# A change to a kernel

A Trainium2 kernel in Tile. Each change is traced through the code before it is run; then its result is given, and at the end why.

## The inputs

From the reference program:

~~~python
D_MODEL = 1024
BATCH = 1
SEQ = 512
DEPTH = 1
HEAD_DIM = 64
N_HEADS_DSA = 8
N_HEADS_MOBA = 8
N_IDX_HEADS = 4
IDX_DIM = 64
DSA_TOPK = 256
MOBA_BLOCK = 256
MOBA_TOPK = 3
N_BUCKETS = 32
MAX_DISTANCE = 128
D_FF = 2816
Q_BLOCK = 128
MOBA_Q_CHUNK = 32
EPS = 1e-6
W_DSA = N_HEADS_DSA * HEAD_DIM
W_MOBA = N_HEADS_MOBA * HEAD_DIM
W_IDX_Q = N_IDX_HEADS * IDX_DIM
SPLIT_SIZES = (W_DSA, W_DSA, W_DSA, W_MOBA, W_MOBA, W_MOBA, W_IDX_Q, IDX_DIM, N_IDX_HEADS, 2 * D_MODEL)
SPLIT_POINTS = tuple(int(v) for v in np.cumsum(SPLIT_SIZES)[:-1])
D_IN = int(sum(SPLIT_SIZES))
kernel_name = 'hybrid_dsa_moba_gated_macaron'
_drawn_inputs = setup_inputs
def setup_inputs(seed: int = 0) -> dict:
    key = jax.random.key(seed)
    ks = jax.random.split(key, 20)
    f32 = jnp.float32
    L = DEPTH
    def dense(k, shape):
        return jax.random.normal(k, shape, f32) * (shape[-2] ** -0.5)
    def gain(k, shape):
        return 1.0 + 0.02 * jax.random.normal(k, shape, f32)
    return {
        'x': jax.random.normal(ks[0], (BATCH, SEQ, D_MODEL), f32),
        'ffn1_norm': gain(ks[1], (L, D_MODEL)),
        'ffn1_w_gu': dense(ks[2], (L, D_MODEL, 2 * D_FF)),
        'ffn1_w_down': dense(ks[3], (L, D_FF, D_MODEL)),
        'mix_norm': gain(ks[4], (L, D_MODEL)),
        'w_in': dense(ks[5], (L, D_MODEL, D_IN)),
        'b_gate': 0.1 * jax.random.normal(ks[6], (L, 2 * D_MODEL), f32),
        'q_norm_dsa': gain(ks[7], (L, HEAD_DIM)),
        'k_norm_dsa': gain(ks[8], (L, HEAD_DIM)),
        'q_norm_moba': gain(ks[9], (L, HEAD_DIM)),
        'k_norm_moba': gain(ks[10], (L, HEAD_DIM)),
        'w_branch_dsa': dense(ks[11], (L, W_DSA, D_MODEL)),
        'w_branch_moba': dense(ks[12], (L, W_MOBA, D_MODEL)),
        'w_out': dense(ks[13], (L, D_MODEL, D_MODEL)),
        'ffn2_norm': gain(ks[14], (L, D_MODEL)),
        'ffn2_w_gu': dense(ks[15], (L, D_MODEL, 2 * D_FF)),
        'ffn2_w_down': dense(ks[16], (L, D_FF, D_MODEL)),
        'rel_bias': 0.1 * jax.random.normal(ks[17], (N_BUCKETS, N_HEADS_DSA + N_HEADS_MOBA), f32),
    }
def setup_inputs(seed=0):
    import zlib
    import numpy as np
    out = dict(_drawn_inputs(seed))
    spreads = {}
    factors = {'ffn1_norm': 4.873,
     'mix_norm': 5.413,
     'b_gate': 8.0,
     'q_norm_dsa': 8.0,
     'k_norm_dsa': 8.0,
     'q_norm_moba': 8.0,
     'k_norm_moba': 8.0,
     'ffn2_norm': 7.302,
     'rel_bias': 5.91}
    for name, (base, spread) in spreads.items():
        noise = np.random.default_rng([zlib.crc32(name.encode()), seed]).standard_normal(out[name].shape)
        drawn = base * np.exp(spread * noise) if base else spread * noise
        out[name] = __import__('jax').numpy.asarray(drawn.astype(out[name].dtype))
    for name, factor in factors.items():
        out[name] = (out[name] * factor).astype(out[name].dtype)
    return out
~~~

## The kernel

This version passes the check below.

~~~python
import math
from contextlib import ExitStack
import numpy as np
import concourse.bass as bass
import concourse.tile as tile
from concourse import mybir
from concourse._compat import with_exitstack
from concourse.masks import make_identity
F32 = mybir.dt.float32
F32R = mybir.dt.float32r
AF = mybir.ActivationFunctionType
ALU = mybir.AluOpType
P = 128
S = 512
D = 1024
F = 2816
DH = 64
NB = 32
TOPK = 128
EPS = 1e-6
BIG = 1e30
NQ = S // P
KD = D // P
C_QA, C_KA, C_VA, C_QB, C_KB, C_VB, C_QI, C_KI, C_G = 0, 512, 1024, 1536, 2048, 2560, 3072, 3328, 3396
NOSYNC = mybir.DependencyInfo(mybir.DependencyClass.NoSync, mybir.DependencyReason.DATA)
def f32(ap):
    return ap.bitcast(F32)
@with_exitstack
def block_kernel(ctx, tc, x, n1, wgu1, wd1, nmix, w_in, b_gate, qn_a, kn_a, qn_b, kn_b,
                 wb_a, wb_b, w_out, n2, wgu2, wd2, rel_bias, onehot, out):
    nc = tc.nc
    def pool(name, bufs=1, **kw):
        return ctx.enter_context(tc.tile_pool(name=name, bufs=bufs, **kw))
    cp = pool("const")
    sb = pool("sb")
    ps = pool("ps", space=bass.MemoryType.PSUM)
    dr = pool("dr", space=bass.MemoryType.DRAM)
    uid = [0]
    group = {"kind": None, "ops": [], "load": None}
    def table_op(kind, *a, **k):
        def after(prior, make):
            op = make()
            for x in prior:
                tc.add_manual_dep(op.ins, x.ins.name, NOSYNC, reason="table set")
            return op
        if group["kind"] != kind:
            prior, group["kind"], group["ops"], group["load"] = group["ops"][-16:], kind, [], None
            group["load"] = after(prior, lambda: nc.scalar.preload_act_table_set(kind))
        op = after([group["load"]], lambda: nc.scalar.activation(*a, **k))
        group["ops"].append(op)
        return op
    def sigmoid(*a, **k):
        table_op("sigmoid_and_others", *a, AF.Sigmoid, **k)
    def log_exp(out, src, fn, **k):
        table_op("natural_log_exp_and_others", out, src, fn, **k)
    ctx.enter_context(tc.manual_schedule(engines={mybir.EngineType.PE}))
    def T(tag, bufs, shape=(P, S), dt=F32, p=sb):
        uid[0] += 1
        return p.tile(list(shape), dt, tag=tag, name=f"{tag}{uid[0]}", bufs=bufs)
    def tmp(dt=F32):
        return T("tmp", 7, (P, S), dt)
    def lt():
        return T("lt", 4)
    def mmps():
        return T("mm", 3, p=ps)
    def sps():
        return T("s", 2, p=ps)
    def tps():
        return T("pt", 2, p=ps)
    def wunit(src, nk, c0, n, eng=nc.gpsimd):
        raw, hi, lo = (T(t, 3, (P, 1024), dt)[:, : nk * n].rearrange("p (k c) -> p k c", k=nk)
                       for t, dt in (("raw", F32), ("whi", F32R), ("wlo", F32R)))
        nc.sync.dma_start(raw, src[:, c0:c0 + n].rearrange("(k p) c -> p k c", p=P))
        nc.scalar.activation(hi, raw, AF.Copy)
        eng.tensor_sub(lo, raw, f32(hi))
        return hi, lo
    def mm3(pt, wh, wl, xh, xl, start, stop):
        nc.tensor.matmul(pt, wh, xh, start=start, stop=False)
        nc.tensor.matmul(pt, wh, xl, start=False, stop=False)
        nc.tensor.matmul(pt, wl, xh, start=False, stop=stop)
    def run(gen):
        for _ in gen:
            pass
    def together(gens, before=lambda k: None):
        for k, _ in enumerate(zip(*gens)):
            before(k)
        for g in gens:
            run(g)
    def mmk(pt, w, xs):
        wh, wl = w
        n = wh.shape[1]
        for k in range(n):
            mm3(pt, wh[:, k, :], wl[:, k, :], xs[k][0], xs[k][1], k == 0, k == n - 1)
            yield
    def split(tag, bufs, src, shape=(P, S)):
        hi = T(tag, bufs, shape, F32R)
        lo = T(tag, bufs, shape, F32R)
        nc.scalar.activation(hi, src, AF.Copy)
        nc.vector.tensor_sub(lo, src, f32(hi))
        return hi, lo
    ident = cp.tile([P, P], F32, name="ident")
    make_identity(nc, ident)
    onesd = cp.tile([P, P], F32, name="onesd")
    nc.gpsimd.memset(onesd, 1.0 / D)
    bd = cp.tile([P, P], F32R, name="bd")
    nc.gpsimd.memset(f32(bd), 0.0)
    nc.gpsimd.memset(f32(bd)[0:DH, 0:DH], 1.0 / DH)
    nc.gpsimd.memset(f32(bd)[DH:P, DH:P], 1.0 / DH)
    idle = lt()
    nc.vector.memset(idle, 0.0)
    warm = T("o", 1, p=ps)
    for _ in range(10):
        nc.tensor.matmul(warm[:, 0:S // 4], idle[:, 0:P], idle[:, 0:S // 4], start=True, stop=True)
    G_N1, G_MIX, G_N2, G_BG, G_QA, G_KA, G_QB, G_KB = 0, 8, 16, 24, 40, 41, 42, 43
    grow = cp.tile([8, P], F32, name="grow")
    nc.sync.dma_start(grow, n1[0].rearrange("(k p) -> k p", p=P))
    xn = []
    def load_x(c):
        xn.append(T("a", 16).rearrange("p (t c) -> p t c", t=NQ))
        nc.sync.dma_start(xn[c], x[:, c * P:(c + 1) * P].rearrange("(t p) c -> p t c", p=P))
    gT = cp.tile([P, 44], F32, name="gT")
    gp = tps()
    nc.tensor.transpose(gp[:, 0:8], grow, ident[0:8, 0:8])
    nc.vector.tensor_copy(gT[:, 0:8], gp[:, 0:8])
    epst = cp.tile([P, 1], F32, name="epst")
    nc.gpsimd.memset(epst, EPS)
    gqk = cp.tile([P, 4], F32, name="gqk")
    grow2 = cp.tile([36, P], F32, name="grow2")
    def load_gains():
        for r, a, n in ((G_MIX, nmix, 8), (G_N2, n2, 8), (G_BG, b_gate, 16)):
            nc.sync.dma_start(grow2[r - 8:r - 8 + n, :], a[0].rearrange("(k p) -> k p", p=P))
        for r, a in ((G_QA, qn_a), (G_KA, kn_a), (G_QB, qn_b), (G_KB, kn_b)):
            for e in range(2):
                nc.sync.dma_start(grow2[r - 8:r - 7, e * DH:(e + 1) * DH], a[0:1, :])
    def turn_gains():
        gp = tps()
        nc.tensor.transpose(gp[:, 0:36], grow2, ident[0:36, 0:36])
        nc.vector.tensor_copy(gT[:, 8:44], gp[:, 0:36])
        for i, f in enumerate((0.0625, -0.5, 0.0625, -0.5)):
            nc.vector.tensor_scalar(gqk[:, i:i + 1], gT[:, G_QA + i:G_QA + i + 1], f, None, op0=ALU.mult)
    def blocks(a):
        return a.rearrange("p (t c) -> p t c", c=P)
    def rev(a):
        o = a[:, P - 1:P]
        return bass.AP(o.tensor, o.offset, [list(o.ap[0]), [P, NQ], [-1, P]])
    def gcol(i):
        return gT[:, i:i + 1]
    h = [cp.tile([P, S], F32, name=f"h{c}") for c in range(KD)]
    def scaled(c, g0, src):
        xh = T("x", 16, (P, S), F32R)
        xl = T("x", 16, (P, S), F32R)
        g = gcol(g0 + c)
        nc.scalar.activation(xh, src, AF.Copy, scale=g)
        nc.vector.scalar_tensor_tensor(xl, src, g, f32(xh), op0=ALU.mult, op1=ALU.subtract)
        return xh, xl
    def squares(c, ssum):
        if c == 0:
            nc.scalar.activation(ssum, h[c], AF.Square)
        else:
            sq = tmp()
            nc.scalar.activation(sq, h[c], AF.Square)
            nc.vector.tensor_add(ssum, ssum, sq)
    def norm_tile(c, g0, ssum):
        x2 = scaled(c, g0, h[c])
        squares(c, ssum)
        return x2
    def rsqrt_parts(v):
        y, b = tmp(), tmp()
        log_exp(y, v, AF.Ln, bias=epst)
        log_exp(y, y, AF.Exp, scale=-0.5)
        nc.vector.scalar_tensor_tensor(b, v, EPS, y, op0=ALU.add, op1=ALU.mult)
        nc.vector.tensor_mul(b, b, y)
        return y, b
    def norm_r(ssum):
        p = tps()
        nc.tensor.matmul(p, onesd, ssum, start=True, stop=True)
        y, b = rsqrt_parts(p)
        r = T("R", 1)
        nc.vector.tensor_scalar(y, y, -0.5, None, op0=ALU.mult)
        nc.vector.scalar_tensor_tensor(r, b, -3.0, y, op0=ALU.add, op1=ALU.mult)
        return r
    PARTS = ((0, 8), (8, 8), (16, 6))
    def ffn(xs, norm, wgu, wd, after, eng, prep, before):
        tiles = []
        def start(f, eng=nc.gpsimd):
            if f < F // P:
                for pt, c0 in ((mmps(), f * P), (sps(), F + f * P)):
                    tiles.append((pt, mmk(pt, wunit(wgu, KD, c0, P, eng), xs)))
        start(0, eng)
        prep()
        together([t[1] for t in tiles], before)
        start(1)
        next(tiles[2][1])
        r = norm()
        for f0, nf in PARTS:
            acts = []
            for f in range(f0, f0 + nf):
                if f > 1:
                    start(f)
                if f in hooks:
                    hooks.pop(f)()
                (pg, gg), (pu, gu) = tiles.pop(0), tiles.pop(0)
                run(gg)
                run(gu)
                g1, s, u1 = tmp(), tmp(), tmp()
                nc.vector.tensor_mul(g1, pg, r)
                sigmoid(s, g1)
                nc.vector.tensor_mul(u1, pu, r)
                nc.vector.tensor_mul(g1, g1, s)
                nc.vector.tensor_mul(u1, g1, u1)
                acts.append(split("a", 16, u1))
            last = f0 + nf == F // P
            for c in range(KD):
                pd = mmps()
                run(mmk(pd, wunit(wd[f0 * P:(f0 + nf) * P], nf, c * P, P), acts))
                nc.vector.scalar_tensor_tensor(h[c], pd, 0.5, h[c], op0=ALU.mult, op1=ALU.add)
                if last:
                    after(c)
    xs1 = []
    ss1 = T("os", 1)
    def turn_x(c):
        if c < KD:
            p = tps()
            for t in range(NQ):
                nc.tensor.transpose(p[:, t * P:(t + 1) * P], xn[c][:, t, :], ident)
            xs1.append(scaled(c, G_N1, p))
            nc.scalar.activation(h[c], p, AF.Copy)
    load_x(0)
    def prep1():
        for c in range(1, KD):
            load_x(c)
        turn_x(0)
        turn_x(1)
    def norm1():
        for c in range(KD):
            squares(c, ss1)
        return norm_r(ss1)
    tab = cp.tile([NB + 1, 16], F32, name="tab")
    nc.gpsimd.memset(tab, BIG)
    fd = dr.tile([16, 640], F32, name="fd")
    ohs = []
    def load_tables():
        nc.sync.dma_start(tab[0:NB, :], rel_bias)
        for i in range(2):
            ohs.append(tmp()[0:NB + 1, 0:320])
            nc.sync.dma_start(ohs[i], onehot[:, i * 320:(i + 1) * 320])
        nc.scalar.activation(tab[0:NB, :], tab[0:NB, :], AF.Copy, scale=-1.0)
    def make_tables():
        for i in range(2):
            p = tps()
            nc.tensor.matmul(p[0:16, 0:320], tab, ohs[i], start=True, stop=True)
            frev = tmp()[0:16, 0:320]
            nc.vector.tensor_copy(frev, p[0:16, 0:320])
            nc.sync.dma_start(fd[:, i * 320:(i + 1) * 320], frev)
    hooks = {3: load_gains, 5: turn_gains, 8: load_tables, 10: make_tables}
    def bias_tile(hd):
        t = T("bias", 2)
        f0 = fd[hd:hd + 1, 0:S]
        nc.sync.dma_start(t, bass.AP(f0.tensor, f0.offset, [[1, P], [1, S]]))
        return t
    us = []
    ss2 = T("os", 1)
    ffn(xs1, norm1, wgu1, wd1, lambda c: us.append(norm_tile(c, G_MIX, ss2)), nc.vector, prep1, lambda k: turn_x(k + 2))
    steps = [0]
    late = []
    def later(n, fn):
        late.append((steps[0] + n, fn))
    def tick():
        steps[0] += 1
        for x in [x for x in late if x[0] <= steps[0]]:
            late.remove(x)
            x[1]()
    def flush():
        while late:
            late.pop(0)[1]()
    def unit(src, nk, c0, xs, post):
        p = mmps()
        for _ in mmk(p, wunit(src, nk, c0, P), xs):
            tick()
            yield
        post(p)
    def proj(c0, post):
        return unit(w_in, KD, c0, us, post)
    def ki_post(p):
        kx = tmp()
        nc.vector.tensor_mul(kx, p, r2)
        for e in range(2):
            nc.scalar.activation(ki[0][e * DH:(e + 1) * DH, :], kx[0:DH, :], AF.Copy)
        for e in range(2):
            nc.vector.tensor_sub(ki[1][e * DH:(e + 1) * DH, :], kx[0:DH, :], f32(ki[0])[0:DH, :])
        wx = tmp()
        nc.scalar.activation(blocks(wx)[DH:DH + 4], rev(kx)[DH:DH + 4], AF.Copy, scale=0.5)
        def tok():
            p = tps()
            for t in range(NQ):
                nc.tensor.transpose(p[:, t * 4:(t + 1) * 4], wx[DH:DH + 4, t * P:(t + 1) * P],
                                    ident[DH:DH + 4, DH:DH + 4])
            nc.vector.tensor_copy(wtok.rearrange("p t c -> p (t c)"), p[:, 0:16])
        later(9, tok)
    def qi_post(p):
        qx = tmp()
        nc.vector.tensor_mul(blocks(qx), rev(p), rev(r2))
        qi.append(split("a", 16, qx))
    def qk_post(p, gain, flip, dst):
        q1 = tmp()
        nc.vector.tensor_mul(q1, p, r2)
        sq = tmp()
        sh, sl = tmp(F32R), tmp(F32R)
        nc.scalar.activation(sh, q1, AF.Square)
        nc.gpsimd.tensor_mul(sq, q1, q1)
        nc.gpsimd.tensor_sub(sl, sq, f32(sh))
        def norm():
            p2 = mmps()
            nc.tensor.matmul(p2, bd, sh, start=True, stop=False)
            nc.tensor.matmul(p2, bd, sl, start=False, stop=True)
            y, b = rsqrt_parts(p2)
            nc.vector.scalar_tensor_tensor(b, b, -3.0, y, op0=ALU.add, op1=ALU.mult)
            if flip:
                nc.vector.tensor_mul(blocks(y), rev(q1), rev(b))
            else:
                nc.vector.tensor_mul(y, q1, b)
            hi, lo = T("qkv", 8, (P, S), F32R), T("qkv", 8, (P, S), F32R)
            nc.scalar.activation(hi, y, AF.Copy, scale=gain)
            nc.vector.scalar_tensor_tensor(lo, y, gain, f32(hi), op0=ALU.mult, op1=ALU.subtract)
            dst.extend([hi, lo])
        later(9, norm)
    def v_post(p, dst):
        vx = tmp()
        nc.vector.tensor_mul(vx, p, r2)
        def turn():
            pt = tps()
            for t in range(NQ):
                nc.tensor.transpose(pt[:, t * P:(t + 1) * P], vx[:, t * P:(t + 1) * P], ident)
            v = T("v", 2, (P, NQ, 2, 2, DH), F32R)
            src = pt.rearrange("p (t e d) -> p t e d", t=NQ, e=2)
            nc.scalar.activation(v[:, :, :, 0, :], src, AF.Copy)
            nc.vector.tensor_sub(v[:, :, :, 1, :], src, f32(v)[:, :, :, 0, :])
            dst.append(v.rearrange("p t e s d -> p t e (s d)"))
        later(6, turn)
    def qkv(br, pr):
        q, k, v = [], [], []
        c0 = (C_QA, C_QB)[br] + pr * P
        g = 2 * br
        return (q, k, v), [proj(c0, lambda p: qk_post(p, gqk[:, g:g + 1], True, q)),
                           proj(c0 + 512, lambda p: qk_post(p, gqk[:, g + 1:g + 2], False, k)),
                           proj(c0 + 1024, lambda p: v_post(p, v))]
    ki = [T("a", 16, (P, S), F32R) for _ in range(2)]
    qi = []
    wtok = cp.tile([P, NQ, 4], F32, name="wtok")
    WOFF = (0, 0, 256, 640)
    work = cp.tile([P, 1152], F32, name="work")
    def score(qt, hd):
        W = P * (qt + 1)
        acc = work[:, WOFF[qt]:WOFF[qt] + W]
        b = slice((hd % 2) * DH, (hd % 2) * DH + DH)
        qh, ql = (a[b, qt * P:(qt + 1) * P] for a in qi[hd // 2])
        p = sps()
        mm3(p[:, 0:W], qh, ql, ki[0][b, 0:W], ki[1][b, 0:W], True, True)
        rl = tmp()
        nc.scalar.activation(rl[:, 0:W], p[:, 0:W], AF.Relu, scale=0.125)
        wc = wtok[:, qt, hd:hd + 1]
        if hd == 0:
            nc.vector.tensor_scalar(acc, rl[:, 0:W], wc, None, op0=ALU.mult)
        else:
            nc.vector.scalar_tensor_tensor(acc, rl[:, 0:W], wc, acc, op0=ALU.mult, op1=ALU.add)
        if hd == 3:
            dg = acc[:, qt * P:W]
            nc.gpsimd.affine_select(out=dg, in_=dg, pattern=[[-1, P]], compare_op=ALU.is_ge, fill=-3e38,
                                    base=P - 1, channel_multiplier=-1)
    def topk(qt):
        W = P * (qt + 1)
        acc = work[:, WOFF[qt]:WOFF[qt] + W]
        for _ in range(TOPK // 8):
            m8 = T("m8", 4, (P, 8))
            nc.vector.max(out=m8, in_=acc)
            nc.vector.match_replace(out=acc, in_to_replace=m8, in_values=acc, imm_value=-2e38)
        nc.vector.tensor_scalar(acc, acc, -2e38, BIG, op0=ALU.not_equal, op1=ALU.mult)
    PTW = 1664
    pts = [[cp.tile([P, PTW], F32R, name=f"pt{i}{j}") for j in range(2)] for i in range(2)]
    for i in range(2):
        for j in range(2):
            nc.gpsimd.memset(f32(pts[i][j])[:, 1408:1536], 0.0)
    def attention(br, pairs, outs, extra):
        sel = br == 0
        bias, prob, tms, osum = {}, {}, {}, {}
        def table(hd):
            if hd < 8:
                bias[hd] = bias_tile(br * 8 + hd)
        def masks(i):
            if sel and i < 32 and i % 4:
                hd, qt = divmod(i, 4)
                W = P * (qt + 1)
                m = T("TM", 2)
                nc.gpsimd.tensor_add(m[:, 0:W], bias[hd][:, S - W:S], work[:, WOFF[qt]:WOFF[qt] + W])
                tms[i] = m[:, 0:W]
        def logits(i):
            if i >= 32:
                return
            hd, qt = divmod(i, 4)
            if qt == 0:
                table(hd + 1)
            e = hd % 2
            b = slice(e * DH, e * DH + DH)
            q, k, _ = pairs[hd // 2]
            W = P * (qt + 1)
            N = max(W, 256)
            p = sps()
            mm3(p[:, 0:N], q[0][b, qt * P:(qt + 1) * P], q[1][b, qt * P:(qt + 1) * P],
                k[0][b, 0:N], k[1][b, 0:N], True, True)
            masks(i + 1)
            pe = lt()
            st = T("st", 8, (P, 4))
            nc.vector.tensor_tensor_reduce(out=pe[:, 0:W], in0=p[:, 0:W],
                                           in1=tms.pop(i) if i in tms else bias[hd][:, S - W:S],
                                           scale=1.0, scalar=3e38, op0=ALU.add, op1=ALU.min, accum_out=st[:, 0:1])
            log_exp(pe[:, 0:W], pe[:, 0:W], AF.Exp, bias=st[:, 0:1], scale=-1.0, accum_out=st[:, 1:2])
            nc.vector.reciprocal(st[:, 2:3], st[:, 1:2])
            nc.vector.tensor_scalar(pe[:, 0:W], pe[:, 0:W], st[:, 2:3], None, op0=ALU.mult)
            prob[i] = pe
        def turn(i):
            hd, qt = divmod(i, 4)
            pe = prob.pop(i)
            pp = tps()
            for kt in range(qt + 1):
                nc.tensor.transpose(pp[:, kt * P:(kt + 1) * P], pe[:, kt * P:(kt + 1) * P], ident)
            def dst(a):
                o = a[:, qt * P + P - 1:qt * P + P]
                return bass.AP(o.tensor, o.offset, [list(o.ap[0]), [384, qt + 1], [-1, P]])
            src = pp[:, 0:(qt + 1) * P].rearrange("p (k c) -> p k c", c=P)
            pth, ptl = pts[hd % 2]
            nc.scalar.activation(dst(pth), src, AF.Copy)
            nc.vector.tensor_sub(dst(ptl), src, dst(f32(pth)))
        def values(hd):
            e = hd % 2
            v = pairs[hd // 2][2][0]
            pth, ptl = pts[hd % 2]
            po = T("o", 1, p=ps)
            for kt in range(NQ):
                q0 = min(kt, 2) * P
                c = 384 * kt + q0
                nc.tensor.matmul(po[:, q0:S], v[:, kt, e, :], pth[:, c:c + S - q0], start=kt == 0, stop=False)
                nc.tensor.matmul(po[:, q0:S], v[:, kt, e, :], ptl[:, c:c + S - q0], start=False, stop=kt == NQ - 1)
            if e == 0:
                osum[0] = T("os", 1)
            ot = lt()
            nc.scalar.activation(ot[0:DH, :], po[DH:P, :], AF.Copy)
            nc.vector.tensor_add(osum[0][e * DH:(e + 1) * DH, :], po[0:DH, :], ot[0:DH, :])
            if e == 1:
                outs.append(split("a", 16, osum[0]))
        table(0)
        logits(0)
        yield 2
        logits(1)
        yield 1
        for i in range(32):
            logits(i + 2)
            yield 1
            turn(i)
            yield 1
            if i % 4 == 1 and i > 4:
                values(i // 4 - 1)
            if extra:
                extra.pop(0)()
            yield 1
        yield 3
        values(7)
    def weave(att, filler, ahead):
        for _ in range(ahead):
            next(filler, None)
        for n in att:
            for _ in range(n):
                next(filler, None)
    def chain(units):
        for u in units:
            yield from u
    def gate(gi, keep):
        def post(p):
            g1 = T("qkv", 8) if 3 <= gi < KD else tmp()
            nc.vector.tensor_mul(g1, p, r2)
            keep[gi] = g1
        return proj(C_G + gi * P, post)
    def branch(wb, c, o, post):
        return unit(wb, 4, c * P, o, post)
    def opened(gi):
        g1 = gates.pop(gi)
        sigmoid(g1, g1, bias=gcol(G_BG + gi))
        return g1
    moba, dsa, jobs_b, jobs_a = [], [], [], []
    for br, pairs, jobs in ((1, moba, jobs_b), (0, dsa, jobs_a)):
        for pr in range(4):
            t, units = qkv(br, pr)
            pairs.append(t)
            jobs.append(units)
    ps3 = [mmps() for _ in range(3)]
    gens = [mmk(p, wunit(w_in, KD, C_QB + 512 * i, P), us) for i, p in enumerate(ps3[:2])]
    together(gens)
    for k, _ in enumerate(mmk(ps3[2], wunit(w_in, KD, C_VB, P), us)):
        if k == 0:
            r2 = norm_r(ss2)
    qk_post(ps3[0], gqk[:, 2:3], True, moba[0][0])
    qk_post(ps3[1], gqk[:, 3:4], False, moba[0][1])
    v_post(ps3[2], moba[0][2])
    for c0, post in ((C_KI, ki_post), (C_QI, qi_post), (C_QI + P, qi_post)):
        run(proj(c0, post))
    ob, oa = [], []
    extra = [lambda qt=qt, hd=hd: score(qt, hd) for qt in range(1, NQ) for hd in range(4)]
    gates = {}
    fill = chain(jobs_b[1] + jobs_b[2] + jobs_b[3] + jobs_a[0] + [gate(KD + c, gates) for c in range(2)])
    weave(attention(1, moba, ob, extra), fill, 12)
    run(fill)
    for qt in range(1, NQ):
        topk(qt)
    mixb = [T("a", 16) for _ in range(KD)]
    for c in range(KD):
        if c + 2 < KD:
            run(gate(KD + c + 2, gates))
        g1 = opened(KD + c)
        run(branch(wb_b, c, ob, lambda p: nc.vector.tensor_mul(mixb[c], p, g1)))
    fill = chain(jobs_a[1] + jobs_a[2] + jobs_a[3] + [gate(c, gates) for c in range(5)])
    weave(attention(0, dsa, oa, []), fill, 12)
    run(fill)
    flush()
    mixed = []
    for c in range(KD):
        if c + 5 < KD:
            run(gate(c + 5, gates))
        g1 = opened(c)
        ma = tmp()
        run(branch(wb_a, c, oa, lambda p: nc.vector.tensor_mul(ma, p, g1)))
        nc.vector.tensor_add(ma, ma, mixb[c])
        mixed.append(split("qkv", 8, ma) if c >= 4 else split("a", 16, ma))
    ss3 = T("os", 1)
    xs2 = []
    def wout_post(c, p):
        nc.vector.tensor_add(h[c], p, h[c])
        xs2.append(norm_tile(c, G_N2, ss3))
    ps2 = [mmps() for _ in range(2)]
    together([mmk(p, wunit(w_out, KD, c * P, P), mixed) for c, p in enumerate(ps2)])
    for c, p in enumerate(ps2):
        wout_post(c, p)
    for c in range(2, KD):
        run(unit(w_out, KD, c * P, mixed, lambda p: wout_post(c, p)))
    def emit(c):
        p = sps()
        for t in range(NQ):
            nc.tensor.transpose(p[:, t * P:(t + 1) * P], h[c][:, t * P:(t + 1) * P], ident)
        o = tmp()
        nc.scalar.activation(o, p, AF.Copy)
        nc.sync.dma_start(out[:, c * P:(c + 1) * P].rearrange("(t p) c -> p t c", p=P),
                          o.rearrange("p (t c) -> p t c", t=NQ))
    def emit_late(c):
        if c:
            emit(c - 1)
    ffn(xs2, lambda: norm_r(ss3), wgu2, wd2, emit_late, nc.gpsimd, lambda: None, lambda k: None)
    emit(KD - 1)
def _onehot():
    i = np.arange(640)
    d = 511 - i
    df = np.maximum(d, 1).astype(np.float32)
    large = 16 + (np.log(df / np.float32(16)) / np.float32(math.log(8)) * np.float32(16)).astype(np.int32)
    b = np.where(d < 16, d, np.minimum(large, NB - 1))
    b = np.where(d < 0, NB, b)
    return (np.arange(NB + 1)[:, None] == b[None, :]).astype(np.float32)
_INS = ["x", "ffn1_norm", "ffn1_w_gu", "ffn1_w_down", "mix_norm", "w_in", "b_gate", "q_norm_dsa", "k_norm_dsa",
        "q_norm_moba", "k_norm_moba", "w_branch_dsa", "w_branch_moba", "w_out", "ffn2_norm", "ffn2_w_gu",
        "ffn2_w_down", "rel_bias"]
def kernel(**inputs):
    import concourse.bacc as bacc
    from concourse.bass_utils import run_bass_kernel_spmd
    nc = bacc.Bacc("TRN2", target_bir_lowering=False, num_devices=1)
    arrays, args = {}, []
    def add(name, a):
        arrays[f"in_{name}_dram"] = a
        args.append(nc.dram_tensor(f"in_{name}_dram", a.shape, mybir.dt.from_np(a.dtype), kind="ExternalInput").ap())
    for name in _INS:
        a = np.ascontiguousarray(inputs[name])
        if a.ndim == 3:
            a = a[0]
        add(name, a)
    add("onehot", _onehot())
    o = nc.dram_tensor("out_0_dram", (S, D), F32, kind="ExternalOutput").ap()
    with tile.TileContext(nc) as tc:
        block_kernel(tc, *args, o)
    r = run_bass_kernel_spmd(nc, [arrays], core_ids=[0])
    return r.results[0]["out_0_dram"].reshape(1, S, D)
~~~

## The check

Each version is built for the chip and then run in the instruction-level simulator with its race detector on. The run must end, and the outputs must be finite and agree with the reference within bounds. A version can fail by a data race, a semaphore race, a deadlock, NaN or inf, wrong values, a read of memory that it has not written, or a refusal by the build. The simulator fills memory that was never written with NaN and refuses most reads of bytes that still belong to an earlier tile. Tile gives a tile its slot at its first write; tiles of one tag take their slots in the order in which the code first writes them, while other ready work may be reordered; a deadlock over slots is found when the kernel is built.

## Change 1, to the kernel above

~~~diff
--- before.py
+++ after.py
@@ -58,9 +58,7 @@
         uid[0] += 1
         return p.tile(list(shape), dt, tag=tag, name=f"{tag}{uid[0]}", bufs=bufs)
     def tmp(dt=F32):
-        return T("tmp", 7, (P, S), dt)
-    def lt():
-        return T("lt", 4)
+        return T("tmp", 8, (P, S), dt)
     def mmps():
         return T("mm", 3, p=ps)
     def sps():
@@ -92,12 +90,14 @@
         for k in range(n):
             mm3(pt, wh[:, k, :], wl[:, k, :], xs[k][0], xs[k][1], k == 0, k == n - 1)
             yield
-    def split(tag, bufs, src, shape=(P, S)):
-        hi = T(tag, bufs, shape, F32R)
-        lo = T(tag, bufs, shape, F32R)
+    def pair_a():
+        return T("a", 16, (P, S), F32R), T("a", 16, (P, S), F32R)
+    def split(dst, src):
+        hi, lo = dst
         nc.scalar.activation(hi, src, AF.Copy)
         nc.vector.tensor_sub(lo, src, f32(hi))
-        return hi, lo
+        return dst
+    HALF = (slice(0, DH), slice(DH, P))
     ident = cp.tile([P, P], F32, name="ident")
     make_identity(nc, ident)
     onesd = cp.tile([P, P], F32, name="onesd")
@@ -106,7 +106,7 @@
     nc.gpsimd.memset(f32(bd), 0.0)
     nc.gpsimd.memset(f32(bd)[0:DH, 0:DH], 1.0 / DH)
     nc.gpsimd.memset(f32(bd)[DH:P, DH:P], 1.0 / DH)
-    idle = lt()
+    idle = tmp()
     nc.vector.memset(idle, 0.0)
     warm = T("o", 1, p=ps)
     for _ in range(10):
@@ -208,7 +208,7 @@
                 nc.vector.tensor_mul(u1, pu, r)
                 nc.vector.tensor_mul(g1, g1, s)
                 nc.vector.tensor_mul(u1, g1, u1)
-                acts.append(split("a", 16, u1))
+                acts.append(split(pair_a(), u1))
             last = f0 + nf == F // P
             for c in range(KD):
                 pd = mmps()
@@ -284,10 +284,10 @@
     def ki_post(p):
         kx = tmp()
         nc.vector.tensor_mul(kx, p, r2)
-        for e in range(2):
-            nc.scalar.activation(ki[0][e * DH:(e + 1) * DH, :], kx[0:DH, :], AF.Copy)
-        for e in range(2):
-            nc.vector.tensor_sub(ki[1][e * DH:(e + 1) * DH, :], kx[0:DH, :], f32(ki[0])[0:DH, :])
+        for b in HALF:
+            nc.scalar.activation(ki[0][b, :], kx[0:DH, :], AF.Copy)
+        for b in HALF:
+            nc.vector.tensor_sub(ki[1][b, :], kx[0:DH, :], f32(ki[0])[0:DH, :])
         wx = tmp()
         nc.scalar.activation(blocks(wx)[DH:DH + 4], rev(kx)[DH:DH + 4], AF.Copy, scale=0.5)
         def tok():
@@ -300,8 +300,12 @@
     def qi_post(p):
         qx = tmp()
         nc.vector.tensor_mul(blocks(qx), rev(p), rev(r2))
-        qi.append(split("a", 16, qx))
-    def qk_post(p, gain, flip, dst):
+        for e, b in enumerate(HALF):
+            q = T("a", 16, (P, S), F32R)
+            nc.scalar.activation(q[b, :], qx[b, :], AF.Copy)
+            nc.vector.tensor_sub(q[HALF[1 - e], :], qx[b, :], f32(q)[b, :])
+            qi.append(q)
+    def qk_post(p, gain, isq, dst):
         q1 = tmp()
         nc.vector.tensor_mul(q1, p, r2)
         sq = tmp()
@@ -315,14 +319,22 @@
             nc.tensor.matmul(p2, bd, sl, start=False, stop=True)
             y, b = rsqrt_parts(p2)
             nc.vector.scalar_tensor_tensor(b, b, -3.0, y, op0=ALU.add, op1=ALU.mult)
-            if flip:
+            t = T("q" if isq else "k", 2, (P, 2, S), F32R)
+            if isq:
                 nc.vector.tensor_mul(blocks(y), rev(q1), rev(b))
+                low = t
             else:
                 nc.vector.tensor_mul(y, q1, b)
-            hi, lo = T("qkv", 8, (P, S), F32R), T("qkv", 8, (P, S), F32R)
-            nc.scalar.activation(hi, y, AF.Copy, scale=gain)
-            nc.vector.scalar_tensor_tensor(lo, y, gain, f32(hi), op0=ALU.mult, op1=ALU.subtract)
-            dst.extend([hi, lo])
+                low = T("kl", 2, (P, S), F32R)
+            for e, h1 in enumerate(HALF):
+                h2 = HALF[1 - e]
+                g = gain[h1]
+                nc.scalar.activation(t[h1, e, :], y[h1, :], AF.Copy, scale=g)
+                if not isq:
+                    nc.scalar.activation(t[h2, e, :], y[h1, :], AF.Copy, scale=g)
+                nc.vector.scalar_tensor_tensor(t[h2, e, :] if isq else low[h1, :], y[h1, :], g, f32(t)[h1, e, :],
+                                               op0=ALU.mult, op1=ALU.subtract)
+            dst.extend([t] if isq else [t, low])
         later(9, norm)
     def v_post(p, dst):
         vx = tmp()
@@ -352,10 +364,11 @@
     def score(qt, hd):
         W = P * (qt + 1)
         acc = work[:, WOFF[qt]:WOFF[qt] + W]
-        b = slice((hd % 2) * DH, (hd % 2) * DH + DH)
-        qh, ql = (a[b, qt * P:(qt + 1) * P] for a in qi[hd // 2])
+        b = HALF[hd % 2]
+        q = qi[hd][:, qt * P:(qt + 1) * P]
         p = sps()
-        mm3(p[:, 0:W], qh, ql, ki[0][b, 0:W], ki[1][b, 0:W], True, True)
+        nc.tensor.matmul(p[:, 0:W], q, ki[0][:, 0:W], start=True, stop=False)
+        nc.tensor.matmul(p[:, 0:W], q[b], ki[1][b, 0:W], start=False, stop=True)
         rl = tmp()
         nc.scalar.activation(rl[:, 0:W], p[:, 0:W], AF.Relu, scale=0.125)
         wc = wtok[:, qt, hd:hd + 1]
@@ -386,13 +399,14 @@
         def table(hd):
             if hd < 8:
                 bias[hd] = bias_tile(br * 8 + hd)
+        def rows(qt):
+            return T(f"l{qt}", 1, (P, P * (qt + 1)))
         def masks(i):
             if sel and i < 32 and i % 4:
                 hd, qt = divmod(i, 4)
                 W = P * (qt + 1)
-                m = T("TM", 2)
-                nc.gpsimd.tensor_add(m[:, 0:W], bias[hd][:, S - W:S], work[:, WOFF[qt]:WOFF[qt] + W])
-                tms[i] = m[:, 0:W]
+                tms[i] = rows(qt)
+                nc.gpsimd.tensor_add(tms[i], bias[hd][:, S - W:S], work[:, WOFF[qt]:WOFF[qt] + W])
         def logits(i):
             if i >= 32:
                 return
@@ -400,22 +414,22 @@
             if qt == 0:
                 table(hd + 1)
             e = hd % 2
-            b = slice(e * DH, e * DH + DH)
-            q, k, _ = pairs[hd // 2]
+            b = HALF[e]
+            (q,), (k, kl), _ = pairs[hd // 2]
             W = P * (qt + 1)
             N = max(W, 256)
             p = sps()
-            mm3(p[:, 0:N], q[0][b, qt * P:(qt + 1) * P], q[1][b, qt * P:(qt + 1) * P],
-                k[0][b, 0:N], k[1][b, 0:N], True, True)
+            qb = q[:, e, qt * P:(qt + 1) * P]
+            nc.tensor.matmul(p[:, 0:N], qb, k[:, e, 0:N], start=True, stop=False)
+            nc.tensor.matmul(p[:, 0:N], qb[b], kl[b, 0:N], start=False, stop=True)
             masks(i + 1)
-            pe = lt()
+            pe = tms.pop(i) if i in tms else rows(qt)
             st = T("st", 8, (P, 4))
-            nc.vector.tensor_tensor_reduce(out=pe[:, 0:W], in0=p[:, 0:W],
-                                           in1=tms.pop(i) if i in tms else bias[hd][:, S - W:S],
+            nc.vector.tensor_tensor_reduce(out=pe, in0=p[:, 0:W], in1=pe if sel and qt else bias[hd][:, S - W:S],
                                            scale=1.0, scalar=3e38, op0=ALU.add, op1=ALU.min, accum_out=st[:, 0:1])
-            log_exp(pe[:, 0:W], pe[:, 0:W], AF.Exp, bias=st[:, 0:1], scale=-1.0, accum_out=st[:, 1:2])
+            log_exp(pe, pe, AF.Exp, bias=st[:, 0:1], scale=-1.0, accum_out=st[:, 1:2])
             nc.vector.reciprocal(st[:, 2:3], st[:, 1:2])
-            nc.vector.tensor_scalar(pe[:, 0:W], pe[:, 0:W], st[:, 2:3], None, op0=ALU.mult)
+            nc.vector.tensor_scalar(pe, pe, st[:, 2:3], None, op0=ALU.mult)
             prob[i] = pe
         def turn(i):
             hd, qt = divmod(i, 4)
@@ -442,11 +456,11 @@
                 nc.tensor.matmul(po[:, q0:S], v[:, kt, e, :], ptl[:, c:c + S - q0], start=False, stop=kt == NQ - 1)
             if e == 0:
                 osum[0] = T("os", 1)
-            ot = lt()
+            ot = tmp()
             nc.scalar.activation(ot[0:DH, :], po[DH:P, :], AF.Copy)
             nc.vector.tensor_add(osum[0][e * DH:(e + 1) * DH, :], po[0:DH, :], ot[0:DH, :])
             if e == 1:
-                outs.append(split("a", 16, osum[0]))
+                outs.append(split(pair_a(), osum[0]))
         table(0)
         logits(0)
         yield 2
@@ -475,7 +489,7 @@
             yield from u
     def gate(gi, keep):
         def post(p):
-            g1 = T("qkv", 8) if 3 <= gi < KD else tmp()
+            g1 = T("kl", 2) if 3 <= gi < KD else tmp()
             nc.vector.tensor_mul(g1, p, r2)
             keep[gi] = g1
         return proj(C_G + gi * P, post)
@@ -528,7 +542,12 @@
         ma = tmp()
         run(branch(wb_a, c, oa, lambda p: nc.vector.tensor_mul(ma, p, g1)))
         nc.vector.tensor_add(ma, ma, mixb[c])
-        mixed.append(split("qkv", 8, ma) if c >= 4 else split("a", 16, ma))
+        if c < 4:
+            m = T("qk"[c % 2], 2, (P, 2, S), F32R)
+            dst = m[:, 0, :], m[:, 1, :]
+        else:
+            dst = pair_a()
+        mixed.append(split(dst, ma))
     ss3 = T("os", 1)
     xs2 = []
     def wout_post(c, p):
~~~

### Trace

1. The hunks, in order.
 - `tmp` goes from 7 to 8 slots; `lt` (4 slots) is gone.
 - `split` takes a destination pair; `pair_a` makes two "a" tiles; `HALF` is new.
 - `idle` moves to "tmp"; `acts` uses `pair_a`.
 - `ki_post` only renames slices.
 - `qi_post` makes one stacked "a" tile per head, four in all.
 - `qk_post` writes "q" 2, "k" 2 (each P,2,S) and "kl" 2 in place of "qkv" 8.
 - `score` and `logits` use two matmuls, the first over 128 rows.
 - `masks` and `logits` share a row tile `l{qt}` with one slot; "TM" is gone.
 - `ot` moves to "tmp"; outputs use `pair_a`.
 - `gate` uses "kl" 2 for gates 3 to 7.
 - `mixed` uses "q"/"k" for c<4 and "a" for c>=4.

2. Space. Removed per partition: lt 8 KiB, qkv 16, TM 4. Added: tmp 2, q 8, k 8, kl 4, rows 0.5+1+1.5+2=5, total 27 against 28. The kernel shrinks by 1 KiB.

3. Stacked index queries: does the product keep its three terms? For e=0, `q[0:64]` is hi and `q[64:128]` is lo. `ki[0]` holds the same 64 rows of hi twice. The 128-row matmul gives hi·hi + lo·hi; `q[b]` with `ki[1][b]` adds hi·lo. For e=1, hi is on 64:128 and `b` picks it, and `ki[1]` is written on both halves. All halves are written before they are read. The `tensor_sub` inputs `qx[b, :]` and `f32(q)[b, :]` start on the same quadrant, so the Vector page's hang condition for inputs in different quadrants does not arise. The values stand.

4. Attention queries: `t[h1, e, :]` is hi, `t[h2, e, :]` lo for q. For k both halves of `t[:, e, :]` are hi, and `low[h1, :]` is lo. `qb[b]` with `kl[b, 0:N]` is hi·lo of head e. The gain is sliced as `gain[h1]`, on the same partitions as `y[h1, :]`; both halves of the pair carry the same 64 gains by `load_gains`. In the accumulation group the first matmul has start=True and covers all of N, the second stop=True on the same 128 output partitions. Nothing is lost.

5. Can the one-slot rows block? `logits(i+2)` is written before `turn(i)`, and it calls `masks(i+3)`. The previous user of that row is i-1, whose `turn` came in the prior trip. For i=5, masks(8) is skipped; for i=6, masks(9) needs row l1 of i=5, turned already. In the unmasked branch the row of i+2 was last held by i-2, also turned. At the tail, i=28 calls masks(31), whose row belonged to 27, turned. In-place reduce with `in1=pe` is elementwise at the same addresses. The rows hold.

6. Do two q/k/kl slots suffice inside attention? Filler calls: 12 ahead, then 2 and 1, so `logits(i+2)` is written at count 15+3i. Unit u posts at call 8(u+1)+1, and its norm runs 8 ticks later. In the DSA attention pair 2's q (u=3) is written at 41 and needs pair 0's last `logits(7)`, at 30. Pair 2's k and kl come at 49. Pair 3's q comes at 65 and k at 73, after `logits(15)` at 54. First uses are `logits(16)` at 57 and `logits(24)` at 81. For jobs_a[0] in the MoBA pass, q at 89 needs `logits(23)`, at 78. Every slot wait points at earlier PE work.

7. Gates in "tmp" and "kl" during the DSA attention. Gates 0, 1, 2 post at 81, 89, 97 into "tmp": three of eight slots, and no norm remains after 73. Gates 3 and 4 post at 105 and 113 into "kl". They need the kl tiles of pairs 2 and 3; the last reader, `logits(31)`, is written at i=29, count 102. Both get slots. After `run(fill)` the two kl slots hold gate 3 and gate 4.

8. The loop after it. `if c + 5 < KD: run(gate(c + 5, gates))` makes gates 5, 6, 7 at c=0, 1, 2, all in "kl". Gate 3 is popped by `opened(c)` only at c=3 and last read by branch 3's `tensor_mul(ma, p, g1)`; gate 4 is freed at c=4. Five of these tiles are meant to live at once, with two slots. Is the wait only a delay?
 - c=0: gate 5's matmuls fill mm slot A. Its `nc.vector.tensor_mul(g1, p, r2)` is the first write of its kl tile, so it waits for gate 3's slot, and A stays held. Branch 0 takes B and frees it.
 - c=1: gate 6's matmuls fill C; its mul waits behind gate 5's in tag order, so C stays held. Branch 1 takes B and frees it.
 - c=2: gate 7's matmuls take B; its mul waits likewise. Branch 2 needs a fourth mm tile, and `mmps` has three.

9. Could another order free one? PE is under `manual_schedule`, and first writes within the "mm" tag follow code order, so branch 3 cannot overtake branch 2. The cycle is: branch 2's matmul needs an mm slot; A is freed by gate 5's mul; that needs gate 3's kl slot; that is freed after branch 3's mul; branch 3's matmuls follow branch 2. Freedom on the vector queue does not help, as no ready instruction releases A, B or C. In the old code the same gates drew on eight "qkv" slots, so five fitted.

10. The remaining hunk: `mixed` for c<4 takes two q and two k slots, free after attention, with `m[:, 0, :]` and `m[:, 1, :]` both [P, S]. For c>=4 eight "a" tiles are needed as mixb is consumed: at c=4 five are free for two, at c=7 eight for eight. No second block arises there.

11. Weighing. The operand changes and row sharing close. The cycle over "kl" and "mm" at c=2 of the last gate loop follows on every schedule, and a deadlock over slots is found at the build, before any value is computed. The forecast is a deadlock.

Verdict before the run: it deadlocks (chance of passing: 3 in 100).

### Result

The version deadlocked.

~~~text
DeadlockException: Deadlock detected!
Tile kl1253_6143 (needed by I-6144, InstTensorTensor from kernel.py::493) is waiting for a slot of tag 'kl' of pool 'sb' (bufs=2); all of that tag's slots are held by kl1237_6048, kl1244_6094.
Tile mm1277_6266 (needed by I-6273, InstMatmult from kernel.py::76) is waiting for a slot of tag 'mm' of pool 'ps' (bufs=3); all of that tag's slots are held by mm1249_6112, mm1260_6172, mm1271_6231.
Tile whi1298_6347 (needed by I-6350, InstActivation from kernel.py::72) is waiting for a slot of tag 'whi' of pool 'sb' (bufs=3); all of that tag's slots are held by whi1279_6268, whi1285_6294, whi1291_6320.
Tile raw1319_6427 (needed by I-6430, InstDMACopy from kernel.py::71) is waiting for a slot of tag 'raw' of pool 'sb' (bufs=3); all of that tag's slots are held by raw1297_6346, raw1304_6373, raw1311_6400.
If the tiles on a line above must be live at the same time, raise bufs= for their tag or give some of them another tag.
  line 601, in kernel: with tile.TileContext(nc) as tc:
~~~

## Trying a fix

Steps 8 and 9 found this fault. Gates 3 and 4 hold kl1237 and kl1244; gate 5 waits for kl1253. mm1249, mm1260 and mm1271 belong to gates 5, 6 and 7, and mm1277 is branch 2. The later three gates need slots outside "kl".

~~~diff
--- before.py
+++ after.py
@@ -490,5 +490,5 @@
     def gate(gi, keep):
         def post(p):
-            g1 = T("kl", 2) if 3 <= gi < KD else tmp()
+            g1 = T("kl", 2) if 3 <= gi < 5 else tmp()
             nc.vector.tensor_mul(g1, p, r2)
             keep[gi] = g1
~~~

Gates 3 and 4 keep the two "kl" slots, and gates 5, 6 and 7 go to "tmp". The peak there is four gates plus `ma`, five of eight slots, and no attention norm remains. Each slot wait then points at earlier work, so the mm tiles drain. Space is unchanged. The remaining risk is a fault in the row sharing, the stacked operands or the last `mixed` tiles that the deadlock hid; recounting shows none. Chance of passing: 88 in 100.

The patched version passed the check.

The run confirms that moving gates 5, 6 and 7 to "tmp" breaks the cycle, and that no hidden fault fails the check; the patched version was not run on a chip. The patch cures the fault and gives up only part of the move to "kl". The sentence that the later three gates need slots outside "kl" is too strong. By the same count, with gate 5 alone moved, blocked gates 6 and 7 would hold two of the three mm slots, and branches 2 and 3 could pass through the third and free gate 3's slot; that version was not run.

## Why change 1 failed

The deciding rule is the stated Tile rule: a slot is given at the first write, in code order within a tag. A tile prefetched ahead of use may wait for a slot that later work frees, unless the blocked first writes hold what that later work needs, or that later work depends on them or is ordered behind them; here the three blocked gates hold all three mm slots. Before the change `T("qkv", 8)` protected these lines, since it fits the five gates live at once.

On a chip. The build stops while the instructions are being ordered, so no program exists and nothing reaches a chip.

The trace in hindsight. Steps 8 and 9 decided the case and hold. The first counts slots against live gates, and the second rules out an escape by another order. Recounting gives the same counts: 81, 89, 97, 105 and 113 for the gates, 102 for `logits(31)`, and 28 KiB against 27.

The patched version keeps everything but the gate line. Its pass supports steps 3 to 7 and 10 together: the stacked products, the one-slot rows, the two-slot "q", "k" and "kl" tiles inside attention, and the last `mixed` tiles. No run tested these hunks one by one.

To carry over. When a tag's slots are cut and long-lived prefetched tiles move onto it, count how many are alive at once in the loop that makes them ahead of use. If they exceed the slots, check whether the blocked first writes together hold every slot of some tag, such as a PSUM tag, that the releasing work or any work ordered before it needs.
